# A change to a kernel

A Trainium2 kernel in raw Bass. Each change is traced through the code before it is run; then its result is given, and at the end why.

## The inputs

From the reference program:

~~~python
D_MODEL = 1024
BATCH = 1
SEQ = 256
DEPTH = 2
HEAD_DIM = 64
DIL_GROUPS = ((128, 1), (512, 4), (2048, 16))
HEADS_PER_DIL_GROUP = 4
N_HEADS_A = HEADS_PER_DIL_GROUP * len(DIL_GROUPS)
N_HEADS_B = 6
N_HEADS_C = 6
N_HEADS = N_HEADS_A + N_HEADS_B + N_HEADS_C
MIX_WIDTH = N_HEADS * HEAD_DIM
WIDTH_A = HEADS_PER_DIL_GROUP * HEAD_DIM
WIDTH_B = N_HEADS_B * HEAD_DIM
WIDTH_C = N_HEADS_C * HEAD_DIM
ROPE_DIM = HEAD_DIM // 4
ROPE_THETA = 500000.0
MOBA_BLOCK = 256
MOBA_TOPK = 3
MOBA_QCHUNK = 32
SB_QBLOCK = 128
D_FF = 4 * D_MODEL
N_BRANCHES = 3
NORM_EPS = 1e-6
IN_COLS = 3 * MIX_WIDTH + N_BRANCHES * D_MODEL
GRID_W = 64
CTX_LEN = 256
MIX_WIDTH_2 = D_MODEL
GROUP_WIDTH = MIX_WIDTH_2 // 2
N_Q_HEADS = GROUP_WIDTH // HEAD_DIM
N_KV_HEADS = N_Q_HEADS // 4
KV_WIDTH = N_KV_HEADS * HEAD_DIM
HYENA_WIDTH = GROUP_WIDTH
HYENA_ORDER = 2
HYENA_SHORT_CONV = 3
HYENA_EMB = 33
HYENA_HIDDEN = 64
HYENA_DECAY_TARGET = 1e-2
HYENA_SHORT_DECAY_PCT = 0.3
Q_BLOCK = 128
def setup_inputs(seed=0):
    out = dict(first_inputs(seed))
    for name, value in second_inputs(seed + 1).items():
        if name != "x":
            out[name + "_2"] = value
    return out
def setup_inputs(seed=0):
    import zlib
    import numpy as np
    out = dict(_drawn_inputs(seed))
    spreads = {}
    factors = {'glob_q_norm_2': 8.0,
     'glob_k_norm_2': 8.0,
     'hy_conv_b_2': 2.932,
     'win_q_norm_2': 8.0,
     'win_k_norm_2': 8.0,
     'win_sink_2': 8.0,
     'nat_q_norm_2': 8.0,
     'nat_k_norm_2': 8.0,
     'nat_rpb_2': 36.111}
    for name, (base, spread) in spreads.items():
        noise = np.random.default_rng([zlib.crc32(name.encode()), seed]).standard_normal(out[name].shape)
        drawn = base * np.exp(spread * noise) if base else spread * noise
        out[name] = jnp.asarray(drawn.astype(out[name].dtype))
    for name, factor in factors.items():
        out[name] = (out[name] * factor).astype(out[name].dtype)
    return out
~~~

## The kernel

This version passes the check below. Parts that the changes do not touch are left out, as marked.

~~~python
import math
from contextlib import ExitStack
import numpy as np
import concourse.bass as bass
from concourse import mybir
F32 = mybir.dt.float32
F32R = mybir.dt.float32r
ACT = mybir.ActivationFunctionType
ALU = mybir.AluOpType
AX_X = mybir.AxisListType.X
P = 128
SEQ = 256
D = 1024
KD = D // P
TILES = SEQ // P
DH = 64
SCALE = DH ** -0.5
EPS = 1e-6
NEG = -1e30
LAYERS = 2
HEADS = 24
MIX = HEADS * DH
ROT = 18
ROPE = 16
N_A, N_B, N_C = 4, 6, 6
GROUPS_A = ((128, 1), (512, 4), (2048, 16))
G_A = len(GROUPS_A)
FF = 4096
CTX = 256
T4 = (SEQ + CTX) // P
N4 = T4 * P
QH = 8
KVH = 2
GW = QH * DH
IN2 = [(0, 512), (512, 768), (768, 1280), (1280, 1792), (1792, 2304), (2304, 2816), (2816, 3328)]
HY = 512
HY_CH = 3 * HY // P
HID, EMB = 64, 33
NA_ROWS, NA_COLS, GRID_W = 8, 16, 64
ROWS = SEQ // GRID_W
REL_R, REL_C = 2 * NA_ROWS - 1, 2 * NA_COLS - 1
TWO_PI = 2.0 * math.pi
# ... lines 43 to 48 stand in the diff
SPLITS = 4
BANKS = 8
ANY_BANK = tuple(range(BANKS))
ATTENTION_BANKS = (0, 1, 2, 3, 4)
GATE_BANKS = (5, 6, 7)
HYENA_BANKS = (0, 1, 2, 3, 4, 5)
MASKS = 4
LATE = 2 + 5 + 1 + 2 + 6 + 4 + 3 + 2
BIASES = ROWS + 2
ADA = 3 * KD
ADA_GROUPS = LAYERS * 6
def constants():
    f = np.float32
    i = np.arange(P)
    c = {"ident": np.eye(P, dtype=f)}
    c["tri"] = (i[:, None] >= i[None, :]).astype(f)
    off = i[:, None] + P - i[None, :]
    on = i[:, None] - i[None, :]
    mask_a = np.zeros((P, G_A, 2, P), f)
    for g, (w, d) in enumerate(GROUPS_A):
        for b, dist in enumerate((off, on)):
            ok = (dist >= 0) & (dist <= w) & (dist % d == 0)
            mask_a[:, g, b] = np.where(ok, 0, NEG)
    c["mask_a"] = mask_a.reshape(P, -1)
    causal = np.where(on >= 0, 0, NEG)
    c["mask_b"] = np.concatenate([np.zeros((P, P)), causal], 1).astype(f)
    strict = np.where(i[None, :] > i[:, None], 0, NEG)
    c["mask_c"] = np.concatenate([strict, np.zeros((P, P)), strict], 1).astype(f)
    pos = np.arange(SEQ, dtype=f)
    inv = np.exp(f(-math.log(500000.0)) * np.arange(0, ROPE, 2, dtype=f) / f(ROPE)).astype(f)
    ang = (pos[:, None] * inv).astype(f).astype(np.float64)
    table = np.concatenate([np.cos(ang), np.sin(ang)], 1).astype(f)
    c["rope_a"] = np.concatenate([table[:P], table[P:]], 1)
    row, col = (np.arange(SEQ) // GRID_W).astype(f), (np.arange(SEQ) % GRID_W).astype(f)
    inv = (f(10000.0) ** (-np.arange(16, dtype=f) / f(16))).astype(f)
    ang = np.concatenate([row[:, None] * inv, col[:, None] * inv], 1).astype(f).astype(np.float64)
    table = np.concatenate([np.cos(ang), np.sin(ang)], 1).astype(f)
# ... lines 86 to 138 left out
class Signal:
    def __init__(self, sem, keys):
        self.sem = sem
        self.value = {k: n + 1 for n, k in enumerate(keys)}
        self.count = 0
    def at(self, *key):
        return self.sem, self.value[key]
    def by(self, *key):
        self.count += 1
        assert self.value[key] == self.count, (self.sem, key)
        return self.sem, self.count
class Steps:
    def __init__(self, eng, sem):
        self.eng, self.sem, self.n, self.last = eng, sem, 0, None
    def __call__(self, instruction, signal=None):
# ... lines 154 to 158 left out
    def settle(self):
        self.eng.wait_ge(*self.last)
def two_blocks(nc, A, C, out):
    ctx = ExitStack()
    with ctx:
        def sb(name, shape):
            return ctx.enter_context(nc.sbuf_tensor(name, shape, F32))
        def sem(name):
            return ctx.enter_context(nc.semaphore(name))
# ... lines 168 to 178 left out
        nstat = sb("nstat", [P, 4, T4 * QH])
        small = sb("small", [P, 64])
        rope_b = sb("rope_b", [P, TILES, DH])
        eps_col = sb("eps_col", [P, 2])
# ... lines 183 to 196 left out
        arena = sb("arena", [P, arena_cols])
# ... lines 198 to 203 left out
        def carve(at, *shape, of=arena, start=0):
            n = int(np.prod(shape))
            assert at[0] + n <= arena_cols, (at[0] + n)
            v = of[:, at[0] - start:at[0] - start + n]
            at[0] += n
            if len(shape) == 2:
                v = v.rearrange("p (a b) -> p a b", a=shape[0])
            elif len(shape) == 3:
                v = v.rearrange("p (a b c) -> p a b c", a=shape[0], b=shape[1])
            elif len(shape) == 4:
                v = v.rearrange("p (a b c d) -> p a b c d", a=shape[0], b=shape[1], c=shape[2])
            return v
        at = [0]
        S = carve(at, 2, 2, 768)
        work = arena[:, 0:2048]
        squares_at = {(0, 0): 0, (1, 3): 0, (0, 1): 2048, (1, 1): 2048}
        ada_rows = arena[:, 2560:3072]
        base = at[0]
        hT = carve(at, 2, KD, SEQ, of=acts_r, start=base)
        PT = [None, carve([at[0] + 5 * SEQ], 768)]
        o_feat = carve([at[0] + KD * SEQ], KD, SEQ)
        oT = carve(at, 2, KD, SEQ, of=acts_r, start=base)
        qkv_at = at[0]
        qkv = carve(at, 3, TILES, MIX)
        qT_at = at[0]
        qkT = carve(at, 2, MIX // P, SEQ)
        at = [qkv_at + 2 * FF // P * SEQ]
        mask_a = carve(at, G_A, SEQ)
        mask_b = carve(at, SEQ)
        mask_c = carve(at, 3, P)
        tri = carve(at, P)
        up_tmp = carve([0], 2, 2, 512)
        gates = carve([qkv_at], TILES, 3, D)
        uT = carve([qkv_at], 2, FF // P, SEQ, of=hidden_r, start=qkv_at)
        xn1 = carve([qT_at], TILES, D)
        rope_tmp = carve([qT_at + 4 * D], 4, TILES, ROT, ROPE // 2)
        merged = carve([qT_at + 2 * D], TILES, D)
        gated = carve([qT_at + 4 * D], 2, 512)
        final_g = carve([27 * D], D)
        final_g2 = carve([28 * D], D)
        assert 27 * D == qkv_at + 2 * FF // P * SEQ
        qkT_end = qT_at + 2 * MIX // P * SEQ
        spread1 = carve([qkT_end], SEQ)
        PT[0] = carve([qkT_end + SEQ], 768)
        assert qkT_end + SEQ + 768 <= 27 * D
# ... lines 249 to 255 stand in the diff
        hT2 = carve(at, 2, KD, N4, of=acts_r, start=base)
        q_at = at[0]
        q2 = carve(at, T4, GW)
        kv2 = carve(at, T4, 2 * KVH * DH)
        k2d = carve([at[0]], T4, KVH, 2 * DH)
        qT2 = carve(at, 2, QH // 2, N4, of=hidden_r, start=qkv_at)
        uc_at = at[0]
        uc = carve(at, HY_CH, N4)
        ag_at = at[0]
        ag = carve(at, 4, N4)
        hg = carve(at, 4, N4)
        assert at[0] == 28 * D
        kT2 = carve([at[0]], 2, KVH, N4, of=keys_r, start=at[0])
        at[0] += D
        at[0] += D
        S4 = carve([0], 4, N4)
        PT2 = carve([4 * N4], 2, N4)
        o2T = carve([q_at], QH // 2, N4)
        oT2 = ag
        xn2 = carve([uc_at], T4, D)
        mod_tmp = carve([uc_at + 4 * D], 2, N4)
        at = [base]
        Z = carve(at, 2, 2, HY)
        gate_sides = carve(at, 4, 2, 2, P)
        all_taps = [carve([base + 4096 + 2048 * od], 2, 2, HY) for od in range(2)]
        taps_sums = [carve([28 * D], 2, HY), carve([2048], 2, HY)]
        yThr = carve([base], 2, 4, N4, of=acts_r, start=base)
        oT2r = carve([base + 4096], 2, 4, N4, of=acts_r, start=base)
        spec = [carve([14336], 2, 2, HY), carve([q_at], 2, 2, HY)]
        hy_skip, hy_rn = hy_cols[:, 0:2, :], hy_cols[:, 2:4, :]
        hy_v, hy_t, hy_delta = (hy_cols[:, n, :] for n in range(4, 7))
        at = [29 * D]
        positions = carve(at, SEQ)[0:EMB, :]
        hyena_w1 = carve(at, HID)[0:EMB, :]
        hyena_w2 = carve(at, HID)[0:HID, :]
        turns_of = carve(at, SEQ)[0:HID, :]
# ... lines 292 to 304 left out
        at = [base + 8 * D]
# ... lines 306 to 320 left out
        at[0] = 24 * D
# ... lines 322 to 353 left out
        masks_loaded = sem("masks_loaded")
# ... lines 355 to 387 left out
        sum_spread = Signal(sem("sum_spread"), soft_pairs + [(l, i) for l in (2, 3) for i in range(len(units_of_block2(l - 2)) // 2)])
        stick_summed = Signal(sem("stick_summed"), sticks)
        merged_ready = Signal(sem("merged_ready"), [(l, c) for l in range(LAYERS) for c in range(2)])
        heads_squared = Signal(sem("heads_squared"), HEADS_OF)
        heads_ready = Signal(sem("heads_ready"), HEADS_OF)
        cond_ready = sem("cond_ready")
        cond_ready_s = Signal(cond_ready, [("sum",), ("done",)])
        ada_ready = Signal(sem("ada_ready"), [(l,) for l in range(LAYERS)])
        sin_in_range = Signal(sem("sin_in_range"), [(0,), (1,)])
        first_tap_cleared = Signal(sem("first_tap_cleared"), [(0,), (1,)])
        taps_summed = Signal(sem("taps_summed"), [(0,), (1,)])
        taps_mixed_1 = sem("taps_mixed_1")
        squares_summed_1 = sem("squares_summed_1")
        delta_scaled = Signal(sem("delta_scaled"), [(0,), (1,)])
        z_folded = sem("z_folded")
        gate_folded = sem("gate_folded")
        gate_scaled = sem("gate_scaled")
        last_gate_scaled = sem("last_gate_scaled")
        odd_copied = Signal(sem("odd_copied"), [(s, c2) for s in range(2) for c2 in range(2)])
        z_ready = Signal(sem("z_ready"), [(0,), (1,)])
        taps_squared = Signal(sem("taps_squared"), [(0,), (1,)])
        taps_mixed = sem("taps_mixed")
        silu_used = Signal(sem("silu_used"), [(0,)])
        pool_step = sem("pool_step")
        bias_masked = sem("bias_masked")
        spectrum_ready = Signal(sem("spectrum_ready"), [(o, s, m) for o in range(2) for s in range(2) for m in range(2)])
        rsqrt_guess = Signal(sem("rsqrt_guess"), [(n,) for n in NORMS])
        probs_ready = Signal(sem("probs_ready"), [(l, i, side) for l, i in soft_pairs for side in range(2)]
                             + [k for k in b2u if kinds[k] != "G"])
        third_scored = Signal(sem("third_scored"), [(l, i) for l, i in b1p if pairs_of_block1()[i][::2] == ("A", 1)])
        heads_split = Signal(sem("heads_split"), [(l, br) for l in range(LAYERS) for br in range(3)])
        softplus_part = Signal(sem("softplus_part"), sticks)
        stick_weights = Signal(sem("stick_weights"), sticks)
        heads_guess = Signal(sem("heads_guess"), HEADS_OF)
        cond_exp = Signal(sem("cond_exp"), [(0,)])
        sin_ready = Signal(sem("sin_ready"), [(0,), (1,)])
        taps_guess = Signal(sem("taps_guess"), [(0,), (1,)])
# ... lines 425 to 434 stand in the diff
        window_gated = sem("window_gated")
        window_split = sem("window_split")
        late_heads = ({1: (0, 1), 2: (0, 2), 3: (0, 3)},
                      dict(enumerate(((2, 0), (2, 1), (3, 0), (3, 1), (3, 2), (3, 3)))))
        PAIRS = len(units_of_block2(0)) // 2
        assert PAIRS == len(units_of_block2(1)) // 2
        number = {}
        uses = [0] * BANKS
        opened = [-1] * BANKS
        HALVES = half_list()
        half_at = {k: n for n, k in enumerate(HALVES)}
        loads_of = [2 if k[0] == "out" or by_features(k) else 1 for k in HALVES]
        quarters = [k + (q,) for k in HALVES if k[0] != "ada" for q in range(2)]
        quarter_at = {k: n for n, k in enumerate(quarters)}
        last_use = {}
        half_used = {}
# ... lines 451 to 456 stand in the diff
            b, n = number[key]
            return bank_filled[b], n + 1
        def emptied(*key):
            b, n = number[key]
            return bank_emptied[b], n + 1
        def x_group(name, l, t, c):
            return (name, l, c, t) if name == "wo" else (name, l, t, c)
        def down_quarter(l, k):
            return quarter_at["down", l, k // 4, k // 2 % 2, k % 2]
        def half_is_loaded(n):
            return half_loaded[n % SLOTS], 16 * sum(loads_of[m] for m in range(n % SLOTS, n + 1, SLOTS))
        def probs_at(l, u):
            return emptied("s", l, u) if kinds[l, u] == "G" else probs_ready.at(l, u)
        def of_last_gates(n):
            return quarters[n][:3] in (("in2", 1, 5), ("in2", 1, 6))
        def split_done(n):
            counted = sum(of_last_gates(m) == of_last_gates(n) for m in range(n + 1))
            return gates_split if of_last_gates(n) else split_ready, counted
        def raw_quarter(n):
            key = quarters[n]
            h, q = half_at[key[:4]], key[4]
            width = 512 if key[0] == "in2" and key[2] == 1 else QUARTER
            return raw[:, h % SLOTS, q * width:(q + 1) * width], w_high[:, n % SPLITS, 0:width], w_low[:, n % SPLITS, 0:width]
        class Splits:
            def __init__(self, one):
                self.one, self.n = one, 0
            def due(self, *key, ahead=0):
                p = position[key] + ahead
                while self.n < len(quarters) and (self.n < SPLITS or position[self.n - SPLITS] <= p):
                    self.next()
            def next(self):
                self.one(self.n)
                self.n += 1
        block = ctx.enter_context(nc.Block())
        @block.tensor
        def _(pe):
# ... lines 493 to 548 left out
            def tokens_by_features(slab, name, acts, tiles, width=512, among=ANY_BANK, ready=None, during=None, apart=False,
# ... lines 550 to 557 left out
                for k, t in order:
# ... lines 559 to 569 left out
                    if k == KD - 1:
                        close_bank(ins, *group, t)
                        if name == "gate":
                            ended_in[(slab[1], "at")].append(group + (t,))
# ... lines 574 to 576 left out
            def run(steps):
                for _ in steps:
                    pass
            def advance(steps, n):
                for _ in range(n):
# ... lines 582 to 584 left out
            def ada_group():
                g = ada_next[0]
                ada_next[0] += 1
                if g == 0:
                    pe.wait_ge(*cond_ready_s.at("done"))
# ... lines 590 to 621 left out
            for l in range(LAYERS):
# ... lines 623 to 630 left out
                for c in range(9):
# ... lines 632 to 641 left out
                    for _ in range(4):
# ... lines 643 to 881 left out
            def feature_groups(l, j, n):
                for c in range(4):
# ... lines 884 to 887 left out
                    for k in range(KD):
                        ins = product(o[:, 0:n], (wh[:, k, :], wl[:, k, :]), (rows[:, 0, k, 0:n], rows[:, 1, k, 0:n]),
                                      k == 0, k == KD - 1)
                        if k == KD - 1:
                            close_bank(ins, *group)
                            end_quarter(key, ins, *group)
                            ended_in.setdefault((2 + l, "at"), []).append(group)
# ... lines 895 to 915 left out
            def attention2(l, filler, per_pair):
# ... lines 917 to 946 left out
                def second(u):
                    pe.wait_ge(*probs_at(2 + l, u))
                    o = open_bank("p", 2 + l, u, 0, among=ATTENTION_BANKS)
                    for n, _ in enumerate(blocks_of(u)):
# ... lines 951 to 1166 left out
        def _(act):
# ... lines 1168 to 1172 left out
            def norm_guess(n, tiles, xn, added=None, x0=0):
                for t in range(tiles):
# ... lines 1175 to 1177 left out
                    run(A_(xn[:, t, :], X[:, x0 + t, :], ACT.Square, accum_out=nstat[:, 0, x0 + t:x0 + t + 1]),
                        squares_ready.by(t) if n == 4 else None)
                rsqrt_from_sums(n, tiles, x0)
            def rsqrt_from_sums(n, tiles, x0):
                cols = slice(x0, x0 + tiles)
                run.settle()
                run(A_(nstat[:, 1, cols], nstat[:, 0, cols], ACT.Ln, bias=eps_col[:, 0:1], scale=1.0 / D))
                run.settle()
                run(A_(nstat[:, 2, cols], nstat[:, 1, cols], ACT.Exp, scale=-0.5), rsqrt_guess.by(n))
            def sequence_evacuate(n, l, s, dst):
                for b in range(4):
# ... lines 1189 to 1192 left out
                    for kk in range(2):
                        k = 2 * b + kk
                        ins = A_(dst[:, 0, k, :], bank("hT", n, b)[:, kk * SEQ:(kk + 1) * SEQ], ACT.Identity,
                                 scale=gain[:, k, s:s + 1], bias=ada_t[:, l, k, s:s + 1])
                        take_high(ins, "hT", n, b) if kk else run(ins)
            def round_weights(n):
                src, high, _ = raw_quarter(n)
# ... lines 1200 to 1207 left out
            def copy_out(dst, src, *key, scale=1.0):
                splits.due(*key)
                act.wait_ge(*filled(*key))
                run(A_(dst, src, ACT.Copy, scale=scale), emptied(*key))
# ... lines 1212 to 1216 left out
            def norm_evacuate(n, which, l, banks_of, due=True):
                for b in banks_of:
# ... lines 1219 to 1221 left out
                    for kk in range(2):
                        k = 2 * b + kk
                        ins = A_(hT[:, 0, k, :], bank("hT", n, b)[:, kk * SEQ:(kk + 1) * SEQ], ACT.Copy,
                                 scale=g_cols[:, which, l, k:k + 1])
                        take_high(ins, "hT", n, b) if kk else run(ins)
            act.wait_ge(ones_set, 1)
            for l in range(LAYERS):
# ... lines 1229 to 1238 left out
                for c in range(9):
# ... lines 1240 to 1246 left out
                    for t in range(TILES):
                        copy_out(qkv[:, c // 3, t, c % 3 * 512:(c % 3 + 1) * 512], bank("qkv", l, c, t)[:, :], "qkv", l, c, t,
                                 scale=nstat[:, 2, t:t + 1])
                if l == 0:
                    act.wait_ge(cond_loaded, 2 * 16)
                    run(A_(cond_e[:, :, :], cond[:, :, 0:2], ACT.Exp, scale=-1.0), cond_exp.by(0))
                U = pairs_of_block1()
                def take_second(i):
# ... lines 1255 to 1257 left out
                    if kind == "C":
                        for side in range(2):
                            act.wait_ge(*emptied("p", l, i, side))
                            run(A_(PT[side][:, 0:384], S[:, i % 2, side, 384:768], ACT.Exp), stick_weights.by(l, i, side))
# ... lines 1262 to 1270 left out
                    kind, p, t = U[i]
                    o = bank("o", l, i)
                    act.wait_ge(*filled("o", l, i))
                    if kind == "C":
                        run(A_(o_feat[:, 5 + p, :], o[:, 0:SEQ], ACT.Copy), emptied("o", l, i))
                        return
                    if i:
                        act.wait_ge(*emptied("o", l, i - 1))
                    n = (1 if kind == "A" else 2) * P
                    run(A_(spread1[:, 0:n], o[:, n:2 * n], ACT.Copy), sum_spread.by(l, i))
                def exponents_of(i):
                    kind, p, t = U[i]
                    for side in range(2):
                        st = stat[:, (2 * i + side) % 4, :, :]
                        s = S[:, i % 2, side, :]
                        if kind == "C":
                            act.wait_ge(*emptied("s", l, i, side))
                            part = s[:, 384:768]
                            run(A_(part, s[:, 0:384], ACT.Abs))
                            run.settle()
                            run(A_(part, part, ACT.Exp, scale=-1.0))
                            run.settle()
                            run(A_(part, part, ACT.Ln, bias=eps_col[:, 1:2]), softplus_part.by(l, i, side))
                            continue
                        act.wait_ge(*bias_ready.at(l, i))
                        if kind == "A":
                            w = blocks_of_pair(kind, t) * P
                            run(A_(s[:, 0:w], s[:, 0:w], ACT.Exp, bias=st[:, 1, 0:1], scale=SCALE, accum_out=st[:, 2, 0:1]),
                                probs_ready.by(l, i, side))
                        else:
                            for tt in range(TILES):
                                x = s[:, tt * P:tt * P + (tt + 1) * P]
                                run(A_(x, x, ACT.Exp, bias=st[:, 1, tt:tt + 1], scale=SCALE, accum_out=st[:, 2, tt:tt + 1]),
                                    probs_ready.by(l, i, side) if tt else None)
                def take_heads_high(br):
                    k = ((0, 2), (2, 5), (5, 8))[br]
                    act.wait_ge(*emptied("o", l, (3, 6, 9)[br]))
# ... lines 1308 to 1336 stand in the diff
                        splits.due("o", l, i - 2)
                    if i:
                        take_second(i - 1)
                    gate_log_steps()
# ... lines 1341 to 1348 stand in the diff
                        splits.due("o", l, i - 1)
# ... lines 1350 to 1359 stand in the diff
                    take_high(A_(hT[:, 0, 2 * b:2 * b + 2, :], bank("mT", l, b)[:, :].rearrange("p (a n) -> p a n", a=2), ACT.Copy),
                              "mT", l, b)
                if l == 0:
                    act.wait_ge(late_loaded, LATE * 16)
                norm_evacuate(2 * l + 1, 1, l, (0, 1))
                splits.due("wo", l, 1, 1)
                norm_evacuate(2 * l + 1, 1, l, (2, 3), due=False)
                norm_guess(2 * l + 1, TILES, xn1, ("wo", l))
                for m in range(16):
                    splits.due("up", l, m)
                    if m >= 2:
                        act.wait_ge(*up_ready.at(l, m - 2))
                    act.wait_ge(*filled("up", l, m))
                    run(A_(up_tmp[:, m % 2, 0, :], bank("up", l, m)[:, :], ACT.Relu), emptied("up", l, m))
                    run.settle()
                    take_high(A_(uT[:, 0, 2 * m:2 * m + 2, :], up_tmp[:, m % 2, 0, :].rearrange("p (a n) -> p a n", a=2), ACT.Square),
                              "up", l, m)
                if l == 0:
                    norm_evacuate(2, 0, 1, (0, 1))
                else:
                    splits.due(down_quarter(1, 4))
                    act.wait_ge(context_loaded, 16)
                    act.wait_ge(*up_ready.at(1, 15))
                    norm_guess(7, TILES, xn_ctx, x0=TILES)
                    for n in range(2):
                        splits.due(down_quarter(1, (5, 9)[n]))
                        act.wait_ge(*sin_in_range.at(n))
                        run(A_(hidden[n], hidden[n], ACT.Sin), sin_ready.by(n))
                    act.preload_act_table_set("natural_log_exp_and_others")
                    splits.due(down_quarter(1, 17))
                    sequence_evacuate(7, 0, 1, hT2[:, :, :, SEQ:N4])
                splits.due("down", l, 1, 1)
            norm_guess(4, TILES, xn1, ("down", 1))
            splits.due(down_quarter(1, 31))
            def gate_rows(l, dst, sequences):
                for s in range(sequences):
                    for c in range(2):
# ... lines 1397 to 1405 left out
            def heads_rsqrt(l, j, n):
                act.wait_ge(*heads_squared.at(l, j))
                run(A_(nstat[:, 1, 0:n], nstat[:, 0, 0:n], ACT.Ln, bias=eps_col[:, 0:1], scale=1.0 / DH))
                run.settle()
                run(A_(nstat[:, 2, 0:n], nstat[:, 1, 0:n], ACT.Exp, scale=-0.5), heads_guess.by(l, j))
            def take_features(l, key):
                c = key[2]
                splits.due(*key)
                if l == 0 and c < HY_CH:
                    act.wait_ge(*filled(*key))
                    run(A_(uc[:, c, :], bank(*key)[:, :], ACT.Identity, scale=conv_w[:, 1, c:c + 1], bias=conv_w[:, 3, c:c + 1]),
                        conv_begun.by(c))
                else:
# ... lines 1419 to 1421 left out
                    run(A_(dst[c // 4][:, c % 4, :], bank(*key)[:, 0:n], ACT.Exp, scale=-1.0))
                    if l == 0:
                        take_sigmoid(0, key)
            def take_sigmoid(l, key):
# ... lines 1426 to 1428 left out
                run(A_(g, g, ACT.Ln, bias=eps_col[:, 1:2]))
                run.settle()
                run(A_(g, g, ACT.Exp, scale=-1.0), silu_exp.by(l, c))
# ... lines 1432 to 1444 left out
            def attention2(l):
# ... lines 1446 to 1451 left out
                for i in range(PAIRS + 1):
# ... lines 1453 to 1458 left out
                    for u in (2 * i, 2 * i + 1) if i < PAIRS else ():
# ... lines 1460 to 1465 left out
                        if kind == "W":
                            run(A_(st[:, 2, 1:2], sink[:, h:h + 1], ACT.Exp, bias=st[:, 1, 0:1]))
                        src = bank("s", 2, u)[:, 0:n] if kind == "G" else S4[:, u % 4, 0:n]
                        run(A_(S4[:, u % 4, 0:n], src, ACT.Exp, bias=st[:, 1, 0:1], scale=SCALE, accum_out=st[:, 2, 0:1]),
# ... lines 1470 to 1506 left out
            def guess_energy(od):
# ... lines 1508 to 1510 left out
                run(A_(hy_t, bank("energy", od)[:, 0:4], ACT.Ln, bias=eps_col[:, 0:1]))
                run.settle()
                run(A_(hy_rn[:, od, :], hy_t, ACT.Exp, scale=-0.5), taps_guess.by(od))
# ... lines 1514 to 1527 left out
            for c in range(4):
                act.wait_ge(gate_folded, c + 1)
                g = gate_sides[:, c]
                A_(g, g, ACT.Copy, scale=hy_rn[:, 0, c:c + 1]).then_inc(gate_scaled, 1)
# ... lines 1532 to 1535 left out
            for c in range(4):
                g = uc[:, 8 + c, :]
                A_(g, g, ACT.Copy, scale=hy_rn[:, 1, c:c + 1]).then_inc(last_gate_scaled, 1)
# ... lines 1539 to 1589 left out
        def _(dve):
# ... lines 1591 to 1599 left out
            def norm_finish(n, tiles, xn, x0=0, also=None):
                dve.wait_ge(*rsqrt_guess.at(n))
                v, y, t = nstat[:, 0, x0:x0 + tiles], nstat[:, 2, x0:x0 + tiles], nstat[:, 3, x0:x0 + tiles]
# ... lines 1603 to 1612 left out
                for tt in range(tiles):
                    run(V.tensor_scalar(xn[:, tt, 0:P], ident[:, :], nstat[:, 2, x0 + tt:x0 + tt + 1], None, ALU.mult),
                        scales_ready.by(n) if tt == tiles - 1 else None)
            def subtract_high(n):
# ... lines 1617 to 1620 left out
                run(V.tensor_tensor(low, src, high.bitcast(F32), ALU.subtract), split_done(n))
            splits = Splits(subtract_high)
            def take_low(x, k, value, signal, *key):
                dve.wait_ge(*high_done[key])
                run(V.tensor_tensor(x[:, 1][k], value, x[:, 0][k].bitcast(F32), ALU.subtract), signal)
            def norm_evacuate(n, which, l, banks_of, due=True):
                for b in banks_of:
# ... lines 1628 to 1630 left out
                    for kk in range(2):
                        k = 2 * b + kk
                        run(V.scalar_tensor_tensor(out=hT[:, 1, k, :], in0=bank("hT", n, b)[:, kk * SEQ:(kk + 1) * SEQ],
                                                   scalar=g_cols[:, which, l, k:k + 1], in1=hT[:, 0, k, :].bitcast(F32),
                                                   op0=ALU.mult, op1=ALU.subtract), emptied("hT", n, b) if kk else None)
# ... lines 1636 to 1659 left out
            def sequence_evacuate(n, l, s, dst, tmp, banks_of=range(4)):
                run.settle()
                for b in banks_of:
# ... lines 1663 to 1669 left out
                    run(V.tensor_tensor(dst[:, 1, 2 * b:2 * b + 2, :], tmp[:, :, 0:SEQ], dst[:, 0, 2 * b:2 * b + 2, :].bitcast(F32),
                                        ALU.subtract), emptied("hT", n, b))
                    run.settle()
            def hidden_layer(n):
# ... lines 1674 to 1679 left out
                run(V.tensor_scalar(k, k, ROUND, None, ALU.subtract))
# ... lines 1681 to 1688 left out
            run(V.memset(eps_col[:, 0:1], EPS))
            V.memset(eps_col[:, 1:2], 1.0).then_inc(ones_set, 1)
            dve.wait_ge(ones_set, 1)
            for l in range(LAYERS):
# ... lines 1693 to 1704 left out
                for j in range(2):
# ... lines 1706 to 1717 left out
                    for t in range(TILES):
# ... lines 1719 to 1728 left out
                        run(V.tensor_tensor(x1, r[0], r[1], ALU.subtract))
# ... lines 1730 to 1740 left out
                def condition():
# ... lines 1742 to 1746 left out
                    run(V.tensor_tensor(cond[:, :, 0:2], cond[:, :, 0:2], cond_e[:, :, :], ALU.mult), cond_ready_s.by("done"))
# ... lines 1748 to 1787 left out
                def take_second(i):
                    kind, p, t = U[i]
                    if kind == "C":
                        for side in range(2):
                            s, b = S[:, i % 2, side, :], bank("p", l, i, side)
                            dve.wait_ge(*filled("p", l, i, side))
                            run(V.tensor_tensor(s[:, 384:768], s[:, 0:384], b[:, 0:384], ALU.subtract), emptied("p", l, i, side))
                        return
                    n = min(4, blocks_of_pair(kind, t)) * P
                    if i:
                        dve.wait_ge(*filled("o", l, i - 1))
                    dve.wait_ge(*filled("p", l, i, 1))
                    run(V.tensor_copy(PT[1][:, 0:n], bank("p", l, i, 1)[:, 0:n]), emptied("p", l, i, 1))
                def stick_sums(i):
                    if U[i][0] == "C":
                        for side in range(2):
                            s = S[:, i % 2, side, :]
                            dve.wait_ge(*softplus_part.at(l, i, side))
                            run(V.scalar_tensor_tensor(out=s[:, 384:768], in0=s[:, 0:384], scalar=0.0, in1=s[:, 384:768],
                                                       op0=ALU.max, op1=ALU.add), stick_summed.by(l, i, side))
                def invert_sums(i):
                    kind, p, t = U[i]
                    if kind != "C":
                        n = 1 if kind == "A" else 2
                        st = stat[:, 2 * i % 4:2 * i % 4 + 2, :, :]
                        for side in range(2):
                            dve.wait_ge(*probs_ready.at(l, i, side))
                        run(V.reciprocal(st[:, :, 3, 0:n], st[:, :, 2, 0:n]), pair_inverted.by(l, i))
                def take_values(i):
                    kind, p, t = U[i]
                    if kind != "C":
                        o = bank("o", l, i)
                        n = (1 if kind == "A" else 2) * P
                        dst = o_feat[:, p, t * P:(t + 1) * P] if kind == "A" else o_feat[:, 2 + p, :]
                        dve.wait_ge(*sum_spread.at(l, i))
                        run(V.tensor_tensor(dst, o[:, 0:n], spread1[:, 0:n], ALU.mult), emptied("o", l, i))
# ... lines 1824 to 1844 stand in the diff
                    if i >= 2:
                        take_values(i - 2)
                    if i < len(U):
                        maximum(i)
                    if i:
                        take_second(i - 1)
                    if i >= 2:
# ... lines 1852 to 1858 stand in the diff
                        splits.due("o", l, i - 1)
                        take_heads_low(2)
                    for key in ended_in[(l, i)]:
                        gate_floor(key)
                    if i < len(U):
# ... lines 1864 to 1870 stand in the diff
                        splits.due("mT", l, b)
                        dve.wait_ge(*high_done["mT", l, b])
                        k = slice(2 * b, 2 * b + 2)
                        run(V.tensor_tensor(hT[:, 1, k, :], bank("mT", l, b)[:, :].rearrange("p (a n) -> p a n", a=2),
                                            hT[:, 0, k, :].bitcast(F32), ALU.subtract), emptied("mT", l, b))
                dve.wait_ge(*gates_ready.at(l, 6 * TILES - 1))
                run.settle()
                for c in range(2):
                    cols = slice(c * 512, (c + 1) * 512)
                    for br in range(3):
                        for t in range(TILES):
                            key = ("y", l, c, t, br)
                            splits.due(*key)
                            dve.wait_ge(*filled(*key))
                            dst = merged[:, t, cols] if br == 0 else gated[:, t, :]
                            run(V.tensor_tensor(dst, bank(*key)[:, :], gates[:, t, br, cols], ALU.mult), emptied(*key))
                            run.settle()
                            if br:
                                run(V.tensor_tensor(merged[:, t, cols], merged[:, t, cols], gated[:, t, :], ALU.add),
                                    merged_ready.by(l, c) if t and br == 2 else None)
                                run.settle()
                    if c == 0:
                        take_merged(0)
                def add_to_x(name, c):
                    for t in range(TILES):
                        key = x_group(name, l, t, c)
                        splits.due(*key)
                        dve.wait_ge(*filled(*key))
                        x = X[:, t, c * 512:(c + 1) * 512]
                        if name == "wo":
                            run(V.tensor_tensor(x, x, bank(*key)[:, :], ALU.add), emptied(*key))
                        else:
                            run(V.scalar_tensor_tensor(out=x, in0=bank(*key)[:, :], scalar=nstat[:, 1, t:t + 1], in1=x,
                                                       op0=ALU.mult, op1=ALU.add), emptied(*key))
                take_merged(1)
                turn_ada()
                take_ada()
# ... lines 1908 to 1917 left out
                run(V.tensor_tensor(nstat[:, 1, 0:TILES], nstat[:, 2, 0:TILES], nstat[:, 2, 0:TILES], ALU.mult))
                run.settle()
                for m in range(16):
# ... lines 1921 to 1930 left out
                    run(V.tensor_tensor(uT[:, 1, k, :], v.rearrange("p (a n) -> p a n", a=2), uT[:, 0, k, :].bitcast(F32),
                                        ALU.subtract), up_ready.by(l, m))
# ... lines 1933 to 1950 left out
            for t in range(TILES):
                dve.wait_ge(*squares_ready.at(t))
                run(V.tensor_tensor_reduce(xn1[:, t, :], xn1[:, t, :], final_g2, 1.0, 0.0, ALU.mult, ALU.add, nstat[:, 0, 8 + t:9 + t]))
            norm_finish(4, TILES, None)
            token_rstd, sums = nstat[:, 2, 0:TILES], nstat[:, 0, 8:8 + TILES]
# ... lines 1956 to 1958 left out
            def heads_norm(l, j, x, tiles, heads, g, rope, dup, ready, dues=()):
# ... lines 1960 to 1974 left out
                run(V.tensor_reduce(nstat[:, 0, 0:n], sq.rearrange("p (a d) -> p a d", d=DH), AX_X, ALU.add), heads_squared.by(l, j))
                rounded(0)
                v, y, t_ = nstat[:, 0, 0:n], nstat[:, 2, 0:n], nstat[:, 3, 0:n]
# ... lines 1978 to 1994 left out
                if rope:
                    hd = DH // 2
                    for t in range(TILES):
# ... lines 1998 to 2007 left out
                        run(V.tensor_tensor(x0, r[0], r[1], ALU.subtract))
# ... lines 2009 to 2040 left out
            def take_head_low(l, j, b):
                key = ("heads", l, j, b)
                dve.wait_ge(*high_done[key])
                if l == 0:
                    x = (qT2, kT2)[j]
                    run(V.tensor_tensor(x[:, 1, b, :], bank(*key)[:, :], x[:, 0, b, :].bitcast(F32), ALU.subtract), emptied(*key))
                    return
                high, low = (wqT, wkT, nqT, nkT)[j]
                if j % 2:
                    run(V.tensor_tensor(low[:, b, :], bank(*key)[:, :], high[:, b, :].bitcast(F32), ALU.subtract), emptied(*key))
                else:
                    k = slice(2 * b, 2 * b + 2)
                    run(V.tensor_tensor(low[:, k, :], bank(*key)[:, :].rearrange("p (a n) -> p a n", a=2), high[:, k, :].bitcast(F32),
                                        ALU.subtract), emptied(*key))
# ... lines 2055 to 2144 left out
            for t in range(TILES):
                run(V.scalar_tensor_tensor(out=X[:, t, :], in0=X[:, t, :], scalar=nstat[:, 2, t:t + 1], in1=final_g,
# ... lines 2147 to 2192 left out
            def finish_spectra(od):
                h = spec[od]
                for which in (1, 0):
# ... lines 2196 to 2199 left out
                    run(V.tensor_tensor(h[:, 1, which, :], other[:, :], h[:, 1, which, :], ALU.subtract), emptied("spec", od, which, which))
# ... lines 2201 to 2227 left out
            run(V.tensor_tensor(all_taps[0][:, 1], all_taps[0][:, 0], all_taps[0][:, 1], ALU.subtract), (taps_mixed, 1))
# ... lines 2229 to 2248 left out
            for s in range(2):
                cols = slice(s * SEQ, (s + 1) * SEQ)
                for c2 in range(2):
# ... lines 2252 to 2255 left out
                    run(V.tensor_tensor(y3[:, :, SEQ - 1:P - 1:-1], even, odd, ALU.subtract), emptied("y2", s, c2))
# ... lines 2257 to 2259 left out
                for c2 in range(2):
# ... lines 2261 to 2263 left out
                    run(V.tensor_tensor(yThr[:, 1, k, cols], y3, yThr[:, 0, k, cols].bitcast(F32), ALU.subtract),
# ... lines 2265 to 2299 left out
        def _(pool):
# ... lines 2301 to 2318 left out
            for n, name in enumerate(("norm_mix", "norm_mlp", "norm_g_2")):
                for l in range(LAYERS):
                    if n + l:
                        loads.append((g_cols[:, n, l, :], A[name][l].rearrange("(k p) -> p k", p=P)))
            loads.append((final_cols[:, :], A["norm_final"].rearrange("(k p) -> p k", p=P)))
            for l in range(LAYERS):
                loads.append((ada_bias[:, l, :], A["b_ada_2"][l].rearrange("(k p) -> p k", p=P)))
            for n, name in enumerate(("glob_q", "glob_k", "win_q", "win_k", "nat_q", "nat_k")):
                loads.append((head_gain[:, n, :], A[name + "_norm_2"][0].partition_broadcast(P)))
            for n in range(3):
                loads.append((conv_w[:, n, :], A["hy_conv_w_2"][0, n].rearrange("(c p) -> p c", p=P)))
            loads.append((conv_w[:, 3, :], A["hy_conv_b_2"][0].rearrange("(c p) -> p c", p=P)))
            for n, name in enumerate(("hy_b1_2", "hy_b2_2", "hy_freq_2")):
                loads.append((hid[:, n:n + 1], A[name].rearrange("a n -> n a")))
            for od in range(2):
                loads.append((hy_skip[:, od, :], A["hy_skip_2"][0, od].rearrange("(c p) -> p c", p=P)))
# ... lines 2335 to 2346 left out
            for c in range(4):
# ... lines 2348 to 2350 left out
                run(G.tensor_tensor(left, left, right_back, ALU.subtract))
# ... lines 2352 to 2366 left out
            for c in range(4):
                g = uc[:, 4 + c, :].rearrange("p (s n) -> p s n", s=2)
                run(G.tensor_tensor(gate_sides[:, c, 0], g[:, :, 0:P], g[:, :, SEQ - 1:P - 1:-1], ALU.add))
                run(G.tensor_tensor(gate_sides[:, c, 1], g[:, :, 0:P], g[:, :, SEQ - 1:P - 1:-1], ALU.subtract), (gate_folded, c + 1))
# ... lines 2371 to 2377 left out
            run(G.tensor_tensor(all_taps[1][:, 1], all_taps[1][:, 0], all_taps[1][:, 1], ALU.subtract), (taps_mixed_1, 2))
            for od in range(2):
                for s in range(2):
                    for m in range(2):
                        y, cross = Y[s][:, 2 * m:2 * m + 2, :], crossed[:, m]
                        pool.wait_ge(*emptied("zf", od, s, m, 1))
                        run(G.tensor_tensor(y[:, 0, :], y[:, 0, :], cross[:, 1, :], ALU.subtract))
# ... lines 2385 to 2402 left out
            for q, n in enumerate(filter(of_last_gates, range(len(quarters)))):
# ... lines 2404 to 2411 left out
                G.tensor_tensor(low, src, high.bitcast(F32), ALU.subtract).then_inc(gates_split, 1)
            pool.wait_ge(*high_done["o3",])
            G.tensor_tensor(oT3r[:, 1], o3T, oT3r[:, 0].bitcast(F32), ALU.subtract).then_inc(window_split, 1)
        @block.sync
        def _(sp):
# ... lines 2417 to 2492 left out
~~~

## The check

Each version is built for the chip and then run in the instruction-level simulator with its race detector on. The run must end, and the outputs must be finite and agree with the reference within bounds. A version can fail by a data race, a semaphore race, a deadlock, NaN or inf, wrong values, a read of memory that it has not written, or a refusal by the build. The simulator fills memory that was never written with NaN and refuses most reads of bytes that still belong to an earlier tile. The race detector takes semaphore waits and drains, with what follows from them, as order. Queue order serves between TensorE's matmuls and transposes, except in the row-tile case below; on another engine it does not order a compute instruction's write after an earlier compute instruction's read, whatever the distance. It also counts as data races, when nothing orders them, two engines on one PSUM bank and 32-partition quadrant, reads included; two matmuls from different row tiles of one tiling mode into one bank and quadrant; and two Pool instructions in which different Q7 cores both read or both write the same 16 partitions, the cores being counted from each operand's start partition. A wait on an engine's compute instruction covers its earlier compute instructions. Most reads of SBUF or PSUM bytes last written under another tensor's name are refused, padding included.

## Change 1, to the kernel above

~~~diff
--- before.py
+++ after.py
@@ -43,6 +43,7 @@
 TWO_PI_HI = float(np.float32(6.28125))
 TWO_PI_LO = float(np.float32(TWO_PI - 6.28125))
 ROUND = 1.5 * 2.0 ** 23
+LOWEST_GATE = -87.0
 PI_IN = float(np.nextafter(np.float32(math.pi), np.float32(0)))
 HALF, QUARTER = 2048, 1024
 SLOTS = 4
@@ -249,7 +250,7 @@
         xn_ctx = carve([0], TILES, D)
         ctx_tmp = carve([2 * D], 2, SEQ)
         assert qT_at + 2 * MIX // P * SEQ <= qkv_at + 2 * FF // P * SEQ
-        gate_log = carve(at, 2, 512)
+        at[0] += D
         rel_pad = carve([at[0] - 2 * GRID_W], 2 * GRID_W)
         rel_toep = carve([qT_at + 2 * D], GRID_W, GRID_W)
         at = [base]
@@ -425,10 +426,7 @@
         conv_begun = Signal(sem("conv_begun"), [(c,) for c in range(HY_CH)])
         silu_exp = Signal(sem("silu_exp"), [(l, c) for l in range(LAYERS) for c in range(8)])
         gates_of = [(l, n) for l in range(LAYERS) for n in range(6 * TILES)]
-        gate_sized = Signal(sem("gate_sized"), gates_of)
-        gate_logged = Signal(sem("gate_logged"), gates_of)
         gates_ready = Signal(sem("gates_ready"), gates_of)
-        gate_exponent = Signal(sem("gate_exponent"), gates_of)
         up_ready = Signal(sem("up_ready"), [(l, m) for l in range(LAYERS) for m in range(16)])
         low_ready = Signal(sem("low_ready"), [("o2",), ("y",), ("y3",)])
         out_gated = Signal(sem("out_gated"), [("o2",), ("y", 0, 0), ("y", 0, 1), ("y", 1, 0), ("y", 1, 1), ("y3",)])
@@ -451,6 +449,9 @@
         ended_in = {}
         high_done = {}
         position = {}
+        def gate_rows_of(key):
+            _, _, c, t = key
+            return gates[:, t, (c - 9) // 2, (c - 9) % 2 * 512:((c - 9) % 2 + 1) * 512]
         def bank(*key):
             return banks[number[key][0]]
         def filled(*key):
@@ -1308,29 +1309,24 @@
                     run.settle()
                     take_high(A_(oT[:, 0, k[0]:k[1], :], o_feat[:, k[0]:k[1], :], ACT.Copy), "oT", l, br)
                 sized, logged, done = [], [], []
-                def gate_size(key):
-                    _, _, c, t = key
-                    n = len(sized)
-                    sized.append(gates[:, t, (c - 9) // 2, (c - 9) % 2 * 512:((c - 9) % 2 + 1) * 512])
-                    splits.due(*key)
-                    if n >= 2:
-                        act.wait_ge(*gate_exponent.at(l, n - 2))
-                    act.wait_ge(*filled(*key))
-                    run(A_(gate_log[:, n % 2, :], bank(*key)[:, :], ACT.Abs, scale=nstat[:, 2, t:t + 1]), gate_sized.by(l, n))
                 def gate_log_steps():
                     new = range(len(logged), len(sized))
                     logged.extend(new)
+                    for n in new:
+                        key, g = sized[n]
+                        act.wait_ge(*emptied(*key))
+                        run(A_(g, g, ACT.Exp, scale=-1.0))
                     run.settle()
                     for n in new:
-                        run(A_(gate_log[:, n % 2, :], gate_log[:, n % 2, :], ACT.Exp, scale=-1.0))
+                        g = sized[n][1]
+                        run(A_(g, g, ACT.Ln, bias=eps_col[:, 1:2]))
+                def gate_exp_steps():
                     run.settle()
-                    for n in new:
-                        run(A_(gate_log[:, n % 2, :], gate_log[:, n % 2, :], ACT.Ln, bias=eps_col[:, 1:2]), gate_logged.by(l, n))
-                def gate_exp_step():
-                    n = len(done)
-                    done.append(n)
-                    act.wait_ge(*gate_exponent.at(l, n))
-                    run(A_(sized[n], sized[n], ACT.Exp), gates_ready.by(l, n))
+                    while len(done) < len(logged):
+                        n = len(done)
+                        done.append(n)
+                        g = sized[n][1]
+                        run(A_(g, g, ACT.Exp, scale=-1.0), gates_ready.by(l, n))
                 for i in range(len(U) + 1):
                     if i >= 2:
                         take_sums(i - 2)
@@ -1341,8 +1337,7 @@
                     if i < len(U):
                         exponents_of(i)
                         splits.due("s", l, i, 1)
-                    while len(done) < len(logged):
-                        gate_exp_step()
+                    gate_exp_steps()
                     if i in (6, 9):
                         take_heads_high((6, 9).index(i))
                     if i == len(U):
@@ -1350,10 +1345,10 @@
                         take_sums(i - 1)
                         take_heads_high(2)
                     for key in ended_in[(l, i)]:
-                        gate_size(key)
+                        splits.due(*key)
+                        sized.append((key, gate_rows_of(key)))
                 gate_log_steps()
-                while len(done) < len(logged):
-                    gate_exp_step()
+                gate_exp_steps()
                 for b in range(4):
                     splits.due("mT", l, b)
                     act.wait_ge(*filled("mT", l, b))
@@ -1824,21 +1819,12 @@
                 def take_heads_low(br):
                     k = slice(*((0, 2), (2, 5), (5, 8))[br])
                     take_low(oT, (slice(None), k), o_feat[:, k, :], heads_split.by(l, br), "oT", l, br)
-                floored, exponents = [], []
                 def gate_floor(key):
-                    _, _, c, t = key
-                    n = len(floored)
-                    floored.append(gates[:, t, (c - 9) // 2, (c - 9) % 2 * 512:((c - 9) % 2 + 1) * 512])
+                    t = key[3]
                     splits.due(*key)
-                    dve.wait_ge(*gate_sized.at(l, n))
-                    run(V.tensor_scalar(floored[n], bank(*key)[:, :], nstat[:, 2, t:t + 1], 0.0, ALU.mult, ALU.min), emptied(*key))
-                def gate_exponents():
-                    run.settle()
-                    while len(exponents) < len(floored):
-                        n = len(exponents)
-                        exponents.append(n)
-                        dve.wait_ge(*gate_logged.at(l, n))
-                        run(V.tensor_tensor(floored[n], floored[n], gate_log[:, n % 2, :], ALU.subtract), gate_exponent.by(l, n))
+                    dve.wait_ge(*filled(*key))
+                    run(V.tensor_scalar(gate_rows_of(key), bank(*key)[:, :], nstat[:, 2, t:t + 1], LOWEST_GATE, ALU.mult, ALU.max),
+                        emptied(*key))
                 for i in range(len(U) + 1):
                     if i:
                         invert_sums(i - 1)
@@ -1852,7 +1838,6 @@
                         splits.due("o", l, i - 2)
                     if i in (7, 10):
                         take_heads_low((7, 10).index(i))
-                    gate_exponents()
                     if i < len(U):
                         splits.due("s", l, i, 1)
                     if i == len(U):
@@ -1864,7 +1849,6 @@
                         stick_sums(i)
                     if l == 0 and i == 3:
                         condition()
-                gate_exponents()
                 take_ada()
                 def take_merged(c):
                     for b in range(2 * c, 2 * c + 2):
~~~

### Trace

1. The diff, hunk by hunk.
 - A constant `LOWEST_GATE = -87.0` is added.
 - The carve of `gate_log` (2 x 512 columns) becomes `at[0] += D`.
 - The signals `gate_sized`, `gate_logged` and `gate_exponent` go; `gates_ready` stays.
 - `gate_rows_of(key)` is added and returns a slice of `gates`.
 - On ScalarE, `gate_size` goes. `gate_log_steps` now waits on `emptied(*key)` and runs Exp and Ln in place on the gate rows. `gate_exp_steps` settles, runs the last Exp and signals `gates_ready`.
 - In the ScalarE loop, `ended_in` keys are only listed, after `splits.due`.
 - On VectorE, `gate_floor` waits on `filled` and writes max(bank * rstd, -87) to `gates`, signalling `emptied`. `gate_exponents` and its two calls go.

2. Space. `gate_log` held 2 * 512 = 1024 columns, and D = 1024, so `at[0]` ends at the same column. `rel_pad` at `at[0] - 2 * GRID_W` keeps its address. The removed accesses can only take away conflicts on those columns.

3. Arithmetic. For the projected value x, the steps are y = max(x, -87), exp(-y), ln(1 + exp(-y)), then exp of minus that, which is 1/(1 + exp(-y)). Can it overflow? The largest exp is e^87, about 6e37, below 3.4e38. In exact arithmetic Ln of that is 87 and the last Exp about 1.6e-38. For large positive x, exp(-y) goes towards 0, Ln(1) = 0 and the gate is 1. Near x = 8, rounding 1 + 3e-4 costs about 6e-8 absolute. The old formula, exp(min(x,0) - ln(1 + exp(-|x|))), is the same function. The floor changes a gate only below e^-87. Values agree to rounding.

4. Operand legality. `V.tensor_scalar(gate_rows_of(key), bank(*key)[:, :], nstat[:, 2, t:t + 1], LOWEST_GATE, ALU.mult, ALU.max)` has one PSUM tensor input, a [P,1] pointer scalar, an fp32 immediate and an SBUF output. The old form differed only in `0.0, ALU.mult, ALU.min`. The ScalarE operations are SBUF to SBUF, with bias `eps_col[:, 1:2]`, set to 1.0. `key[3]` is t, as in the four-way unpacking, and c runs from 9 to 14, giving branches 0 to 2 and halves 0 and 1.

5. Does the VectorE write to `gates` now collide with earlier users of those columns? `gates` starts at `qkv_at` and is 2 * 3 * 1024 = 6144 columns. `qkv` is 3 x 2 x 1536, so its q and k are columns 0 to 6143 and v starts at 6144: only q and k are overlaid. The old write waited on `gate_sized`, itself behind `filled(*key)`. The new one has `dve.wait_ge(*filled(*key))`. TensorE's transposes of q and k feed the scores and precede the gate products, and they depend on ScalarE's `copy_out` and VectorE's rotation. That wait thus covers both the reads and the writers. Each of the 12 keys has its own rows, so no row is rewritten within a layer. The Trainium skill says a same-engine read after a write needs a semaphore on VectorE. The `nstat[:, 2]` values were already written by VectorE in `norm_finish`, with many settles since.

6. ScalarE's in-place chain. The sequence is `act.wait_ge(*emptied(*key))`, Exp, `run.settle()`, Ln for every new n, later `run.settle()` and the last Exp.
 - Exp reads what VectorE wrote: `emptied` is attached to that tensor_scalar.
 - Ln reads what Exp wrote: settle waits on the last call, and a wait covers earlier instructions. With two new keys both Exps are covered.
 - The last Exp reads Ln: other calls from `exponents_of(i)` may come between, but settle on the latest still covers Ln. In the tail, settle directly follows Ln.
 With no new keys, settle waits on an already issued instruction and cannot block for ever.

7. Semaphore counts. `gates_of` has 6 * 2 = 12 per layer; `done` runs 0 to 11 and each calls `gates_ready.by(l, n)` in order. VectorE waits on `gates_ready.at(l, 11)`, then settles, so its product reads finished gates. The bank counter gets one increment per gate, from the same VectorE instruction as before. Can the late ScalarE wait on `emptied` be met by a different increment? The next increment of that bank needs TensorE to refill it, and TensorE reopens a bank behind the previous emptying. The order is fixed, so the wait is sound.

8. PSUM. Formerly ScalarE and VectorE both read the bank. Now only VectorE does, after `filled`, and TensorE reuses the bank after `emptied`. The pairing of two readers is gone.

9. Deadlock. There are 4 + 3 + 3 = 10 units. Keys of `ended_in[(l, i)]` are handled by VectorE at the end of its trip i and by ScalarE in trip i + 1, after `take_second(i)`.
 - Trip 1, the first with keys: ScalarE lists the keys. In trip 2 it waits on VectorE's `gate_floor`, whose only new need is TensorE's `filled`. The old ScalarE already waited on that `filled` in trip 1.
 - Middle, i = 7 (a C unit): before its `gate_floor`, VectorE's trip needs `take_heads_low(0)`, fed by ScalarE's trip 6. `stick_sums(7)` comes after the floor and needs `exponents_of(7)`, which ScalarE has issued before trip 8. In trip 8, ScalarE's `take_second(7)` already waits on VectorE's trip 8, behind the floor of trip 7.
 - Last, i = 10: VectorE needs `take_sums(9)` and `take_heads_high(2)`, issued in ScalarE's trip 10 before the final `gate_log_steps`.
 The split calls with the same keys remain on both engines. No cycle forms.

10. Waits lost with the removed blocks: does something else lean on them?
 - VectorE loses `gate_sized` and `gate_logged`. Its writes to `stat` follow `invert_sums`, which waits on `probs_ready`. The scores of C units are read by ScalarE's Abs before `softplus_part`, on which `stick_sums` waits. `take_values` has `sum_spread`; `take_low` has `high_done`. The body of `maximum` is not printed, but its fill comes from TensorE.
 - ScalarE loses `filled` of the gate and `gate_exponent`. Is `PT` safe from being overwritten while TensorE reads it? In trip i, `take_sums(i - 2)` waits on `filled("o", l, i - 2)` before `take_second(i - 1)` writes `PT`. `spread1` has `emptied("o", l, i - 1)`. `take_heads_high` waits on its own `emptied("o", ...)`.
 - `norm_guess` later rewrites `nstat[:, 2]`. ScalarE has by then waited on every gate's `emptied`, so VectorE's scalar reads are over.

11. Weighing. No printed line still names a removed signal. The riskiest new access is ScalarE's in-place Exp on rows VectorE has just written, closed by `act.wait_ge(*emptied(*key))`. Next is VectorE's write over q and k without the ScalarE handshake, closed by `filled`. No fault stands; the forecast is that the version runs to the end with matching values.

Verdict before the run: it passes the check (chance of passing: 90 in 100).

### Result

The version passed the check.

## Why change 1 passed

A near version failed with a data race:

~~~text
RaceCondition: Single-core race (core 0)
WRITE(arena) without proper synchronization with prior op READ(arena) which is Pool instruction #10, but this WRITE is only synchronized with Pool instructions through #4. The current op is SDMA packets on HWDGE queue of SP (qSPDynamicHW) engines 0,1,2,3,4,5,6,7,8,9,10,11,12,13,14,15 (#15 on engine 0).
Prior Instruction I-14825 :  PL TensorCopy wait:S[pool_step]>=2 out=[dt.float32@arena_set+22528:[[30720, 120], [1, 64]]] in=[dt.float32@arena_set+29119:[[30720, 120], [1, 64]]]  update:S[pool_step]++1
[cut]
~~~

From that version to this one:

~~~diff
--- before.py
+++ after.py
@@ -251,4 +251,5 @@
         ctx_tmp = carve([2 * D], 2, SEQ)
         assert qT_at + 2 * MIX // P * SEQ <= qkv_at + 2 * FF // P * SEQ
+        at[0] += D
         rel_pad = carve([at[0] - 2 * GRID_W], 2 * GRID_W)
         rel_toep = carve([qT_at + 2 * D], GRID_W, GRID_W)
~~~

The easiest line to lose was the space that `gate_log` left behind. Its carve, 2 x 512 = 1024 columns, also moved `at[0]`, and `rel_pad = carve([at[0] - 2 * GRID_W], 2 * GRID_W)` is placed from that count. `at[0] += D` keeps it.

The masks start at 27 * 1024 = 27648 and take 768 + 256 + 384 + 128 = 1536 columns, to 29184. With the line, `at[0]` is 30208 and `rel_pad` is 30080 to 30207, as before the change. Without it, `rel_pad` is 29056 to 29183: the columns of `tri`, and inside `final_g2` (28672 to 29695).

The near version's message fits. Its Pool copy reads from 29119 = 29056 + 63 and writes at 22528, the start of `rel_toep`. An SP DMA then writes arena columns while ordered only after Pool instructions through #4, and the read is #10. The message does not name the DMA's target; it is likely the load of `tri`. The deciding rule is the race detector's, shown by the message: a write needs a wait that covers an earlier read by another engine.

The gate chain itself holds by `act.wait_ge(*emptied(*key))` before the first Exp and `run.settle()` before Ln and before the last Exp.

On a chip. No chip run of this version is shown, and a pass in the simulator leaves that open.

The trace in hindsight. Step 2 decided it: the carve and the replacement both advance 1024 columns, so `rel_pad` keeps its address. It did not say what sits below that address; the printed carves show it, and the near run shows that it matters. Steps 5 to 10 close the new gate handshake, and the clean run settles in the simulator the in-place Exp and the write over q and k. Step 5 rested on unprinted TensorE transposes, step 7 on the unprinted bank opening, and step 10 on the unprinted body of `maximum`.

To carry over. When a removed buffer was carved from a running offset, check every later carve that is placed relative to that offset, and work out in columns which buffer it would land on if the advance were dropped.
